# A change to a kernel

A Trainium2 kernel in raw Bass. Each change is traced through the code before it is run; then its result is given, and at the end why.

## The inputs

From the reference program:

~~~python
D_MODEL = 1024
BATCH = 1
SEQ = 1024
DEPTH = 2
ALPHA = (2 * DEPTH) ** 0.25
BETA = (8 * DEPTH) ** -0.25
N_EVEN = (DEPTH + 1) // 2
N_ODD = DEPTH // 2
CHUNK = 128
A_WIDTH = D_MODEL // 2
A_GROUPS = 4
A_GROUP_DIM = A_WIDTH // A_GROUPS
B_HEADS = 8
B_KV_HEADS = 2
B_HEAD_DIM = (D_MODEL // 2) // B_HEADS
CMP_STRIDE = 16
CMP_BLOCK = 2 * CMP_STRIDE
SEL_BLOCK = 64
N_SELECT = 16
WINDOW = 512
Q_BLOCK = 128
N_BUCKETS = 32
MAX_DISTANCE = 1024
CONV_WIDTH = 31
FFN_HIDDEN = ((8 * D_MODEL // 3 + 255) // 256) * 256
PROJ_WIDTH = 2 * A_WIDTH + B_HEADS * B_HEAD_DIM + 6 * B_KV_HEADS * B_HEAD_DIM + 3 * B_HEADS
NEG_INF = -1e30
FORCE = 1e9
kernel_name = "hybrid_gmlp_nsa_conformer_deepnorm"
~~~

The reference program's inputs, by name, type and shape:

~~~text
x: float32 [1, 1024, 1024]
rel_bias: float32 [32, 8]
hyb_w_in: float32 [1, 1024, 2328]
hyb_w_out: float32 [1, 1024, 1024]
gmlp_ln_g: float32 [1, 512]
gmlp_ln_b: float32 [1, 512]
gmlp_w_s: float32 [1, 4, 128, 128]
gmlp_b_s: float32 [1, 4, 128]
cmp_pe_k: float32 [1, 32, 64]
cmp_w1_k: float32 [1, 2048, 64]
cmp_w2_k: float32 [1, 64, 64]
cmp_pe_v: float32 [1, 32, 64]
cmp_w1_v: float32 [1, 2048, 64]
cmp_w2_v: float32 [1, 64, 64]
conv_w_in: float32 [1, 1024, 2048]
conv_b_in: float32 [1, 2048]
conv_dw_w: float32 [1, 31, 1024]
conv_dw_b: float32 [1, 1024]
conv_ln_g: float32 [1, 1024]
conv_ln_b: float32 [1, 1024]
conv_w_out: float32 [1, 1024, 1024]
conv_b_out: float32 [1, 1024]
ffn_w_gate: float32 [2, 1024, 2816]
ffn_w_up: float32 [2, 1024, 2816]
ffn_w_down: float32 [2, 2816, 1024]
norm_mix_g: float32 [2, 1024]
norm_mix_b: float32 [2, 1024]
norm_ffn_g: float32 [2, 1024]
norm_ffn_b: float32 [2, 1024]
~~~

## The kernel

This version passes the check below. Parts that the changes do not touch are left out, as marked.

~~~python
from contextlib import ExitStack
import numpy as np
import concourse.bass as bass
import concourse.mybir as mybir
from concourse.alu_op_type import AluOpType as ALU
F32 = mybir.dt.float32
F32R = mybir.dt.float32r
BF16 = mybir.dt.bfloat16
ACT = mybir.ActivationFunctionType
P = 128
D = 1024
SEQ = 1024
KT = D // P
TT = SEQ // P
HALF = 512
# ... lines 16 to 20 left out
HEADS = 8
KV_HEADS = 2
G = HEADS // KV_HEADS
# ... lines 24 to 27 left out
N_CMP = SEQ // CMP_STRIDE - 1
# ... lines 29 to 39 left out
FG = FT // 2
CONV_W = 31
PAD = CONV_W - 1
PE_TAPS = 7
DVE_TAPS = CONV_W - PE_TAPS
RING = 6
RAWS = 2
# ... lines 47 to 51 left out
class Chunk:
    def __init__(self, slot, raw, number, landed, before):
        self.slot, self.raw, self.number, self.landed, self.before = slot, raw, number, landed, before
        self.used = before + 1
class Stream:
    def __init__(self):
        self.count, self.uses, self.landed = 0, [0] * RING, [0] * RAWS
    def take(self, slots, dmas=1):
        out = []
        for slot in slots:
            raw = self.count % RAWS
            self.landed[raw] += 16 * dmas
            self.count += 1
            out.append(Chunk(slot, raw, self.count, self.landed[raw], self.uses[slot]))
            self.uses[slot] += 1
        return out
    def loop(self, slots, trips):
        first = self.take(slots)
        for _ in range(trips - 1):
            self.take(slots)
        per = len(slots)
        assert per % RAWS == 0 and len(set(slots)) == per
        def trip(n):
            return [Chunk(c.slot, c.raw, per * n + c.number, (16 * per // RAWS) * n + c.landed, n + c.before)
                    for c in first]
# ... lines 77 to 89 left out
    return r
GROUP_COUNT = {"w_out": KT // 2, "ffn0": FG, "conv_out": KT // 2, "ffn1": FG}
NORM_OF = {"w_out": 1, "ffn0": 2, "conv_out": 3, "ffn1": 4}
UNITS = [(i, kv) for kv in range(KV_HEADS) for i in range(TT)]
def window(i):
# ... lines 95 to 101 stand in the diff
        first = len(steps)
        steps += [(u, j * P, P, "sel", j) for j in range(i + 1)]
        k0, nk = window(i)
        steps += [(u, SEQ + j * P, P, "win", k0 // P + j) for j in range(nk // P)]
        steps.append((u, SEQ + WINDOW + P, min(N_CMP, 8 * i + 7), "cmp", 0))
        of.append((first, len(steps)))
    return steps, of
STEPS, STEPS_OF = key_tiles()
def attention_order():
    def softmax(u):
        out = []
        for g in range(G):
            out += [("logits", u, g)] + ([("norm", u, g - 1)] if g else [])
        return out + [("norm", u, G - 1)]
    order = softmax(0)
    for u in range(len(UNITS)):
        nxt = softmax(u + 1) if u + 1 < len(UNITS) else []
        first, last = STEPS_OF[u]
        m, n = 0, last - first
        for k in range(n):
            order.append(("step", u, first + k))
            to = min(len(nxt), -(-len(nxt) * (k + 1) // max(1, n - LEAD)))
# ... lines 124 to 128 left out
    return order + [("out", len(UNITS) - 1, 0)]
def build(nc, a):
    ring = plan()
    at, here = {}, [(nc.sbuf_base + 63) // 64 * 64]
    def sb(name, shape, dt=F32, offset=None):
        size = int(np.prod(shape[1:])) * (2 if dt == BF16 else 4)
        if offset is None:
            offset = here[0]
            here[0] += (size + 31) // 32 * 32
        assert offset + size <= nc.sbuf_usable_end, name
        at[name] = offset
        return nc.alloc_sbuf_tensor_at(name, shape, dt, offset=offset)
    resid = sb("resid", [P, TT, D])
    xt_hi = sb("xt_hi", [P, KT, SEQ], F32R)
    xt_lo = sb("xt_lo", [P, KT, SEQ], F32R)
    wt_hi = sb("wt_hi", [P, RING, D], F32R)
    wt_lo = sb("wt_lo", [P, RING, D], F32R)
    wt_raw = sb("wt_raw", [P, RAWS, D])
    ident = sb("ident", [P, P])
    ident_b = sb("ident_b", [P, P], BF16)
    ones_m = sb("ones_m", [P, P])
# ... lines 150 to 157 stand in the diff
    v_stats = sb("v_stats", [P, TT, 6])
    w2 = sb("w2", [P, 2, DH])
    pe_col = sb("pe_col", [P, 2, CMP_BLOCK])
    hid = sb("hid", [P, 2, 64])
    pe_bias = sb("pe_bias", [P, 2])
    row_ok = sb("row_ok", [P, 1])
    q_t = sb("q_t", [P, 4, SEQ])
    ks = sb("ks", [P, KV_HEADS, 2, SEQ], F32R)
    vg = sb("vg", [P, TT, VG])
    cr = sb("cr", [P, 2, SEQ])
    low = sb("low", [P, 2, G, 3])
    den = sb("den", [P, 2, G, 3])
    inv = sb("inv", [P, 2, G, 3])
    kc = sb("kc", [P, KV_HEADS, 64], F32R)
    vc = sb("vc", [64, KV_HEADS, DH])
    o = at["q_t"]
# ... lines 174 to 179 left out
    u_act = sb("u_act", [P, SEQ], F32, o + 10240)
    o = at["vg"]
# ... lines 182 to 184 left out
    rows = sb("rows", [40, P], F32, o + 5152)
    qs = sb("qs", [P, 2, 2, G, P], F32R, at["cr"])
    o = at["resid"]
    mix_a = sb("mix_a", [P, GROUPS, SEQ], F32, o)
    v_tok = sb("v_tok", [P, TT, A_WIDTH], F32, o + 16384)
# ... lines 190 to 199 stand in the diff
    gate_act = sb("gate_act", [P, SEQ], F32, misc + 16384)
    h_f = sb("h_f", [P, SEQ], F32, misc + 20480)
    ln_g = sb("ln_g", [P, D], F32, misc + 33792)
    ln_b = sb("ln_b", [P, D], F32, misc + 37888)
    acc = sb("acc", [P, KT, SEQ], F32, misc)
    taps = sb("taps", [P, KT, CONV_W], F32, misc + 32768)
# ... lines 206 to 212 stand in the diff
    tap_w = sb("tap_w", [P, CONV_W + 1], F32, at["wt_hi"] + 4 * D * 4 + 2 * PE_TAPS * P * 4)
    diag = sb("diag", [P, 2, PE_TAPS, P], F32, at["wt_hi"] + 4 * D * 4)
    ps = nc.alloc_psum_tensor("ps", [P, 8, HALF], F32)
    def sem(*names):
        made = [nc.alloc_semaphore(n) for n in names]
        return made if len(made) > 1 else made[0]
    def sems(name, keys):
        return {k: nc.alloc_semaphore(f"{name}_{k}") for k in keys}
    x_in, w_in, w_used = sems("x_in", range(TT)), sems("w_in", range(RAWS)), sems("w_used", range(RING))
    w_hi, w_lo = sem("w_hi", "w_lo")
# ... lines 223 to 229 stand in the diff
    vg_done, vg_out, feat_act, feat_dve = sem("vg_done", "vg_out", "feat_act", "feat_dve")
    u_mul, mix_done, mix_add, a_hi, a_lo, gates_ok = sem("u_mul", "mix_done", "mix_add", "a_hi", "a_lo", "gates_ok")
    cmp_done, cmp_act, cmp_dve = sem("cmp_done", "cmp_act", "cmp_dve")
    qs_ok, s_done, s_min, p_exp, p_norm = sem("qs_ok", "s_done", "s_min", "p_exp", "p_norm")
    pt_done, pt_copied, pv_done, o_hi, o_lo = sem("pt_done", "pt_copied", "pv_done", "o_hi", "o_lo")
    y_done, y_free = sems("y_done", GROUP_COUNT), sems("y_free", GROUP_COUNT)
    silu_done, h_prod, h_hi, h_lo = (sems(n, range(DEPTH)) for n in ("silu_done", "h_prod", "h_hi", "h_lo"))
    tap_in, tap_t, tap_ok, outb_in, outb_ok = sem("tap_in", "tap_t", "tap_ok", "outb_in", "outb_ok")
    glu_sig, glu_free, conv_v, pad_ok = sem("glu_sig", "glu_free", "conv_v", "pad_ok")
    diag_ok, part_done, part_added, tap_w_ok = sem("diag_ok", "part_done", "part_added", "tap_w_ok")
    mean_ok, cen, sq_ok, sq_used, var_sd, nrm, act_ok, act_hi, act_lo = sem(
        "mean_ok", "cen", "sq_ok", "sq_used", "var_sd", "nrm", "act_ok", "act_hi", "act_lo")
    out_done = sem("out_done")
# ... lines 243 to 246 left out
    def tile_cols(t):
        return slice(t * P, (t + 1) * P)
    def raw(c):
        return wt_raw[:, c.raw, :]
    def load_chunk(sp, c, pieces):
        if not (isinstance(c.number, int) and c.number <= RAWS):
            sp.wait_ge(w_lo, c.number - RAWS)
        for dst, src in pieces:
            sp.dma_start(dst, src).then_inc(w_in[c.raw], 16)
    def split_hi(act, c):
        act.wait_ge(w_in[c.raw], c.landed)
        if not (isinstance(c.before, int) and c.before == 0):
            act.wait_ge(w_used[c.slot], c.before)
        nc.scalar.copy(wt_hi[:, c.slot, :], raw(c)).then_inc(w_hi, 1)
    def split_lo(dve, c):
        dve.wait_ge(w_hi, c.number)
        nc.vector.tensor_tensor(wt_lo[:, c.slot, :], raw(c), wt_hi[:, c.slot, :], ALU.subtract).then_inc(w_lo, 1)
    def feature_product(pe, c, b):
        pe.wait_ge(w_lo, c.number)
        for k in range(KT):
            hi, lo = wt_hi[:, c.slot, tile_cols(k)], wt_lo[:, c.slot, tile_cols(k)]
            for n, (w, x) in enumerate(((hi, xt_hi), (hi, xt_lo), (lo, xt_hi))):
                for h in range(2):
                    last = nc.tensor.matmul(ps[:, b + h, :], w, x[:, k, h * HALF:(h + 1) * HALF],
                                            start=(k == 0 and n == 0), stop=(k == KT - 1 and n == 2))
        last.then_inc(w_used[c.slot], 1)
    def token_product(pe, name, cs, left, group, turn=False):
        pe.wait_ge(w_lo, cs[1].number)
        for t in range(TT):
            for h in range(2):
                q = 2 * t + h
                pe.wait_ge(y_free[name], 16 * group + (q + 1))
                cols_h = slice(h * HALF, (h + 1) * HALF)
                for j, c in enumerate(cs):
                    lh, ll = (x[:, tile_cols(t)] for x in left[j])
                    rh, rl = wt_hi[:, c.slot, cols_h], wt_lo[:, c.slot, cols_h]
# ... lines 283 to 288 left out
                if q < 15:
                    last.then_inc(y_done[name], 1)
            if turn and t >= 2:
                turn_tile(pe, NORM_OF[name], t - 2)
        if turn:
# ... lines 294 to 306 stand in the diff
            ins.then_inc(v_step, 1)
        steps_of_v[0] += len(made)
        dve.wait_ge(v_step, steps_of_v[0])
    def turn_tile(pe, event, t):
        if event == 0:
            pe.wait_ge(x_in[t], 16)
        else:
            pe.wait_ge(ln_done, TT * (event - 1) + t + 1)
        if t >= 2:
            pe.wait_ge(turned_lo, TT * event + t - 1)
        for k in range(KT):
            last = nc.tensor.transpose(ps[:, 2 * (t % 2) + k // 4, tile_cols(k % 4)], resid[:, t, tile_cols(k)], ident[:])
# ... lines 319 to 321 left out
    def turn_hi(act, event, t):
        act.wait_ge(turned, TT * event + t + 1)
        nc.scalar.copy(xt_hi[:, :, tile_cols(t)], turned_view(t)).then_inc(turned_hi, 1)
    def turn_lo(dve, event, t):
        dve.wait_ge(turned_hi, TT * event + t + 1)
        nc.vector.tensor_tensor(xt_lo[:, :, tile_cols(t)], turned_view(t), xt_hi[:, :, tile_cols(t)],
                                ALU.subtract).then_inc(turned_lo, 1)
    def scale_tile(act, t):
# ... lines 330 to 378 stand in the diff
        def par(dst, src):
            pool.dma_start(dst, src).then_inc(par_in, 16)
        par(ws[:], a["gmlp_w_s"].rearrange("g t s -> t g s"))
        par(rbias[:], a["rel_bias"])
        par(onehot[:], a["bucket_onehot"])
        for dst, name, n in ((gmlp_g[:], "gmlp_ln_g", A_WIDTH), (gmlp_b[:], "gmlp_ln_b", A_WIDTH),
                             (gmlp_bs[:], "gmlp_b_s", A_WIDTH)):
            src = bass.AP(a[name].tensor, 0, [[0, P], [1, n]])
            par(dst.rearrange("p g t -> p (g t)") if name == "gmlp_b_s" else dst, src)
        for kv, n in enumerate("kv"):
            for h in range(2):
                par(pe_row[kv * CMP_BLOCK:(kv + 1) * CMP_BLOCK, h * DH:(h + 1) * DH], a[f"cmp_pe_{n}"])
                par(w2[h * DH:(h + 1) * DH, kv, :], a[f"cmp_w2_{n}"])
        r = 0
        for n, k in (("conv_b_in", 2 * KT), ("conv_dw_b", KT)):
            par(rows[r:r + k, :], a[n].rearrange("(k p) -> k p", p=P))
            r += k
        par(rows[r:r + KT, :], a["conv_ln_g"].rearrange("(k p) -> k p", p=P))
        par(rows[r + KT:r + 2 * KT, :], a["conv_ln_b"].rearrange("(k p) -> k p", p=P))
    def norm_params(sp, name):
        layer, kind = divmod(NORM_OF[name] - 1, 2)
        for dst, n in ((ln_g, "g"), (ln_b, "b")):
            src = bass.AP(a[f"norm_{('mix', 'ffn')[kind]}_{n}"].tensor, layer * D, [[0, P], [1, D]])
            sp.dma_start(dst[:], src).then_inc(ln_in, 16)
    def ffn_loads(sp, layer):
        wg, wu, wd = (a[n][layer] for n in ("ffn_w_gate", "ffn_w_up", "ffn_w_down"))
        def columns(c, w, f):
            load_chunk(sp, c, [(raw(c).rearrange("p (k n) -> p k n", k=KT),
                                w[:, bass.ds(f * P, P)].rearrange("(k p) n -> p k n", p=P))])
        def down(c, f):
            load_chunk(sp, c, [(raw(c), wd[bass.ds(f * P, P), :])])
# ... lines 410 to 417 left out
        sp.wait_ge(ln_done, TT * (2 * layer + 1))
# ... lines 419 to 430 left out
    def sync_program(sp):
        def v_chunk(j):
            c, src = ring["v"][j], w_in_ap[2 * j * P:(2 * j + 2) * P, A_WIDTH:2 * A_WIDTH]
            load_chunk(sp, c, [(raw(c).rearrange("p (k n) -> p k n", k=2), src.rearrange("(k p) n -> p k n", p=P))])
        for t in range(TT):
            sp.dma_start(resid[:, t, :], a["x"][tile_cols(t), :]).then_inc(x_in[t], 16)
# ... lines 437 to 440 left out
        for j, c in enumerate(ring["vg"]):
            nk = min(3, KT - 3 * j)
            dst = raw(c)[:, 0:nk * VG].rearrange("p (k n) -> p k n", k=nk)
# ... lines 444 to 447 left out
        for n, (c, col) in enumerate(zip(ring["feat"], FEATURE_COLS)):
            load_chunk(sp, c, [(raw(c).rearrange("p (k n) -> p k n", k=KT),
                                w_in_ap[:, col:col + P].rearrange("(k p) n -> p k n", p=P))])
# ... lines 451 to 456 left out
        sp.wait_ge(bias_out, 16)
        sp.wait_ge(a_lo, GROUPS)
        for h0 in (0, G):
            if h0:
                sp.wait_ge(cmp_done, 3)
# ... lines 462 to 476 stand in the diff
        with sp.Fori(0, KT // 2) as n:
            for j, c in enumerate(ring["conv_in"](n)):
                src = a["conv_w_in"][:, bass.ds((j % 2) * D + (2 * n + j // 2) * P, P)]
                load_chunk(sp, c, [(raw(c).rearrange("p (k n) -> p k n", k=KT), src.rearrange("(k p) n -> p k n", p=P))])
        for k, c in enumerate(ring["conv_out"]):
            load_chunk(sp, c, [(raw(c), a["conv_w_out"][tile_cols(k), :])])
        ffn_loads(sp, 1)
        for t in range(TT):
            sp.wait_ge(ln_done, 3 * TT + t + 1)
            sp.dma_start(a["out"][tile_cols(t), :], resid[:, t, :]).then_inc(out_done, 16)
        sp.wait_ge(out_done, 16 * TT)
    def ffn_pe(pe, layer):
        name = f"ffn{layer}"
        def gate(c, f):
            if not (isinstance(f, int) and f == 0):
                pe.wait_ge(silu_done[layer], f)
            feature_product(pe, c, 0)
        def up(c, f):
            if not (isinstance(f, int) and f == 0):
                pe.wait_ge(h_prod[layer], f)
            feature_product(pe, c, 2)
        def down(cs, group, turn=False):
            pe.wait_ge(h_lo[layer], 2 * group + 2)
            token_product(pe, name, cs, [(h_hi_t[:, j], h_lo_t[:, j]) for j in range(2)], group, turn)
# ... lines 501 to 514 left out
        down(ring[name + "_last"], FG - 1, turn=layer == 0)
    def attention_pe(pe):
        def logits(u, g, branch):
            i, kv = UNITS[u]
            piece = (u * G + g) * 2 + branch
# ... lines 520 to 522 left out
            if piece >= 2:
                pe.wait_ge(s_min, 3 * ((piece - 2) // 2) + (1 if branch == 0 else 3))
            qh, ql = qs[:, u % 2, 0, g, :], qs[:, u % 2, 1, g, :]
            k0, nk = (0, (i + 1) * P) if branch == 0 else window(i)
            for c0 in range(0, nk, HALF):
                n = min(HALF, nk - c0)
                out, keys = ps[:, b + c0 // HALF, 0:n], ks[:, kv, branch, k0 + c0:k0 + c0 + n]
# ... lines 530 to 538 left out
                last = nc.tensor.matmul(out, ql, kc[:, kv, 0:n], start=False, stop=True)
            last.then_inc(s_done, 1)
        def turn(s):
            u, col, n, _, _ = STEPS[s]
            if s == STEPS_OF[u][0]:
                pe.wait_ge(p_norm, G * (u + 1))
# ... lines 545 to 551 stand in the diff
        def values(s):
            u, _, n, branch, j = STEPS[s]
            _, kv = UNITS[u]
            copied(s)
            if s == STEPS_OF[u][0] and u >= 2:
                pe.wait_ge(o_lo, 2 * (u - 1))
# ... lines 558 to 560 left out
            nc.tensor.matmul(ps[half, 7, :], v, probs_t[s % BUFS][0:n], start=(s == STEPS_OF[u][0]),
                             stop=(s == STEPS_OF[u][1] - 1)).then_inc(pv_done, 1)
        for what, u, n in attention_order():
# ... lines 564 to 566 left out
            elif what == "step":
                turn(n)
                if n >= LAG:
                    values(n - LAG)
        for n in range(len(STEPS) - LAG, len(STEPS)):
            values(n)
    def tensor_program(pe):
# ... lines 574 to 577 left out
        for g in range(GROUPS):
            nc.tensor.transpose(ps[:, 4, tile_cols(g)], ws[:, g, :], ident[:]).then_inc(small_t, 1)
        nc.tensor.transpose(ps[:, 5, 0:40], rows[:], ident[0:40, 0:40]).then_inc(small_t, 1)
        nc.tensor.transpose(ps[:, 5, 64:128], pe_row[:], ident[0:64, 0:64]).then_inc(small_t, 1)
# ... lines 582 to 669 left out
        pe.wait_ge(o_lo, 2 * len(UNITS))
        pe.wait_ge(a_lo, GROUPS)
        def out_product(name):
            for n in range(GROUP_COUNT[name]):
                if name == "conv_out":
                    pe.wait_ge(act_lo, 2 * n + 2)
                token_product(pe, name, ring[name][2 * n:2 * n + 2],
                              [(xt_hi[:, k], xt_lo[:, k]) for k in (2 * n, 2 * n + 1)], n,
                              turn=n == GROUP_COUNT[name] - 1)
        pe.wait_ge(tap_in, 16)
        for k in range(KT):
            last = nc.tensor.transpose(ps[:, 0, k * 32:k * 32 + CONV_W], tap_rows[:, tile_cols(k)], ident[0:CONV_W, 0:CONV_W])
        last.then_inc(tap_t, 1)
        out_product("w_out")
        ffn_pe(pe, 0)
        conv = ring["conv_in"]
        def values_and_gates(T, c):
            if not (isinstance(T, int) and T == 0):
# ... lines 688 to 702 stand in the diff
            for h in range(2):
                ins = nc.tensor.matmul(ps[:, 6 + h, :], ones_m[:], acc[:, T:T + 1, h * HALF:(h + 1) * HALF]
                                       if isinstance(T, int) else acc[:, bass.ds(T, 1), h * HALF:(h + 1) * HALF],
                                       start=first, stop=last)
            if last:
                ins.then_inc(mean_ok, 1)
        def conv_trip(n):
            c = conv(n)
            for j in range(2):
                T = 2 * n + j
                values_and_gates(T, c[2 * j:2 * j + 2])
                if isinstance(T, int):
                    if T >= 1:
                        tap_products(T - 1, (j + 1) % 2)
                else:
                    mean_share(T - 2)
                    tap_products(T - 1, (j + 1) % 2)
        conv_trip(0)
        values_and_gates(2, conv(1)[0:2])
        mean_share(0, first=True)
        tap_products(1, 1)
        values_and_gates(3, conv(1)[2:4])
        mean_share(1)
# ... lines 726 to 733 stand in the diff
            for h in range(2):
                last = nc.tensor.matmul(ps[:, 2 + h, :], ones_m[:], square[:, k % 2, h * HALF:(h + 1) * HALF],
                                        start=(k == 0), stop=(k == KT - 1))
            last.then_inc(sq_used, 1)
        out_product("conv_out")
        ffn_pe(pe, 1)
    def ffn_act(act, layer):
        name = f"ffn{layer}"
        def silu(c, f):
            act.wait_ge(w_used[c.slot], c.used)
            if not (isinstance(f, int) and f == 0):
                act.wait_ge(h_prod[layer], f)
            nc.scalar.activation(gate_act[:], banks(0), ACT.Silu).then_inc(silu_done[layer], 1)
# ... lines 747 to 755 left out
        def trip(n, more):
# ... lines 757 to 764 left out
            if more:
# ... lines 766 to 772 left out
    def turned_probs(s):
        return ps[0:STEPS[s][2], 4 + s % BUFS, :].rearrange("p (g q) -> p g q", q=P)
    def unit_out(u):
        return ps[(u % 2) * DH:(u % 2 + 1) * DH, 7, :].rearrange("p (t r q) -> p r t q", r=2, q=P)
    def attention_act(act):
        for what, u, n in attention_order():
# ... lines 779 to 785 stand in the diff
                    nc.scalar.activation(part, part, ACT.Exp, bias=low[:, u % 2, n, b:b + 1], scale=-1.0,
                                         accum_out=den[:, u % 2, n, b:b + 1]).then_inc(p_exp, 1)
            elif what == "step":
                keys = STEPS[n][2]
                act.wait_ge(pt_done, n + 1)
                if n >= BUFS:
                    act.wait_ge(pv_done, n - BUFS + 1)
                nc.scalar.copy(probs_t[n % BUFS][0:keys], turned_probs(n)).then_inc(pt_copied, 1)
            elif what == "out":
                act.wait_ge(pv_done, STEPS_OF[u][1])
                out = unit_out(u)
                for r in range(2):
                    nc.scalar.copy(xt_hi[r * DH:(r + 1) * DH, 4 + 2 * kv:6 + 2 * kv, tile_cols(i)], out[:, r]).then_inc(o_hi, 1)
    def scalar_program(act):
        for t in range(TT):
            turn_hi(act, 0, t)
# ... lines 802 to 806 left out
        act.dma_start(a["bias_scratch"], bias_row[:].unsqueeze(1).broadcast_to([HEADS, P, BIAS_ROW])).then_inc(bias_out, 16)
# ... lines 808 to 816 left out
        nc.scalar.activation(v_rstd[:], v_mean[:, :, 1], ACT.Sqrt, bias=eps_c[:, 0:1]).then_inc(v_sd, 1)
# ... lines 818 to 840 left out
        for kv in range(2):
# ... lines 842 to 844 left out
            nc.scalar.activation(hid[:, kv, 0:N_CMP], ps[:, kv, 0:N_CMP], ACT.Gelu_apprx_tanh,
                                 bias=pe_bias[:, kv:kv + 1]).then_inc(cmp_act, 1)
# ... lines 847 to 853 left out
        def out_act(name, done, following):
            cs = ring[name]
            for k in range(KT):
                if done <= k < 6:
                    split_hi(act, cs[k])
                if name == "w_out":
                    act.wait_ge(x_in[k], 32)
# ... lines 861 to 867 stand in the diff
        for c in ring["conv_in"](0):
            split_hi(act, c)
        norm_act(act, "ffn0")
        def conv_trip(n, more):
            c, nxt = ring["conv_in"](n), ring["conv_in"](n + 1) if more else None
            for j in range(2):
                act.wait_ge(w_used[c[2 * j + 1].slot], c[2 * j + 1].used)
                if not (isinstance(n, int) and 2 * n + j == 0):
                    act.wait_ge(glu_free, 2 * n + j)
                act.nop()
                nc.scalar.activation(glu_g[:], banks(2), ACT.Sigmoid,
                                     bias=cols[:, bass.ds(2 * n + (KT + j), 1)]).then_inc(glu_sig, 1)
                if more:
# ... lines 881 to 887 left out
        for k in range(KT):
# ... lines 889 to 891 left out
            nc.scalar.activation(square[:, k % 2, :], acc[:, k, :], ACT.Square).then_inc(sq_ok, 1)
# ... lines 893 to 895 left out
        nc.scalar.activation(conv_rs[:], banks(2), ACT.Sqrt, bias=eps_c[:, 0:1]).then_inc(var_sd, 1)
        for k in range(KT):
            act.wait_ge(nrm, k + 1)
            nc.scalar.activation(acc[:, k, :], acc[:, k, :], ACT.Silu, scale=cols[:, 3 * KT + k:3 * KT + k + 1],
                                 bias=cols[:, 4 * KT + k:4 * KT + k + 1]).then_inc(act_ok, 1)
# ... lines 901 to 906 left out
    def ffn_dve(dve, layer):
        name = f"ffn{layer}"
        def prod(c, f):
# ... lines 910 to 913 left out
            nc.vector.tensor_tensor(h_f[:], banks(2), gate_act[:], ALU.mult).then_inc(h_prod[layer], 1)
        def lo(f, j):
            dve.wait_ge(h_hi[layer], f + 1)
            nc.vector.tensor_tensor(h_lo_t[:, j, :], h_f[:], h_hi_t[:, j, :], ALU.subtract).then_inc(h_lo[layer], 1)
        dve.sem_inc(y_free[name], 4)
# ... lines 919 to 924 left out
        def trip(n, more):
# ... lines 926 to 928 left out
            for q in range(16):
                add_bank(dve, name, c[2], n, q)
# ... lines 931 to 934 left out
            if more:
# ... lines 936 to 943 left out
    def attention_dve(dve):
        for what, u, n in attention_order():
            i, kv = UNITS[u]
            par = u % 2
            if what == "logits":
                g, h = n, kv * G + n
                k0, nk = window(i)
                nc_ = min(N_CMP, 8 * i + 7)
                if g == 0 and u >= 2:
# ... lines 953 to 959 stand in the diff
                    dve.wait_ge(s_done, piece + 1)
                    s = banks(b)
                    todo = [(1, pr[:, 0:(i + 1) * P], s[:, 0:(i + 1) * P], nbias[:, h, SEQ - (i + 1) * P:SEQ])]
                    if branch:
                        c0 = SEQ - P - P * i + CMP_BLOCK - 1
                        todo = [(2, pr[:, WIN0:WIN0 + nk], s[:, 0:nk], nbias[:, h, SEQ - nk:SEQ]),
                                (0, pr[:, CMP0:CMP0 + nc_], s[:, HALF + P:HALF + P + nc_],
                                 nbias[:, h, c0:c0 + CMP_STRIDE * (nc_ - 1) + 1:CMP_STRIDE])]
                    for col, out, logit, bias in todo:
                        nc.vector.tensor_tensor_reduce(out, logit, bias, 1.0, 3.0e38, ALU.add, ALU.min,
                                                       low[:, par, g, col:col + 1]).then_inc(s_min, 1)
            elif what == "norm":
                g, h = n, kv * G + n
                k0, nk = window(i)
                nc_ = min(N_CMP, 8 * i + 7)
                r = inv[:, par, g, :]
                dve.wait_ge(p_exp, 3 * (u * G + g) + 3)
                v_wait(dve, nc.vector.reciprocal(r, den[:, par, g, :]))
                if u == 0 and g == 0:
                    dve.wait_ge(gates_ok, 1)
# ... lines 980 to 986 stand in the diff
            elif what == "out":
                out = unit_out(u)
                for r in range(2):
                    dve.wait_ge(o_hi, 2 * u + 2)
                    to = (slice(r * DH, (r + 1) * DH), slice(4 + 2 * kv, 6 + 2 * kv), tile_cols(i))
                    nc.vector.tensor_tensor(xt_lo[to], out[:, r], xt_hi[to], ALU.subtract).then_inc(o_lo, 1)
    def vector_program(dve):
# ... lines 994 to 1003 left out
        for n, src in enumerate((ps[0:HEADS, 6, 0:third], ps[0:HEADS, 7, 0:third], ps[0:HEADS, 5, P:P + third])):
            nc.vector.tensor_scalar(bias_row[:, n * third:(n + 1) * third], src, -1.0, None, ALU.mult).then_inc(small_c, 1)
        for c in ring["vg"][:2]:
            split_lo(dve, c)
        for t in range(TT):
            dve.wait_ge(v_gelu, t + 1)
            v_wait(dve, nc.vector.bn_stats(v_stats[:, t, :], v_tok[:, t, :]))
            nc.vector.bn_aggr(v_mean[:, t, :], v_stats[:, t, :]).then_inc(v_mv, 1)
# ... lines 1012 to 1014 left out
        v_wait(dve, nc.vector.reciprocal(v_rstd[:], v_rstd[:]))
        dve.wait_ge(bias_out, 16)
        for t in range(TT):
# ... lines 1018 to 1023 left out
            v_wait(dve, nc.vector.tensor_scalar(x, x, v_mean[:, t, 0:1], v_rstd[:, t:t + 1], ALU.subtract, ALU.mult))
            v_wait(dve, nc.vector.tensor_tensor(x, x, gmlp_g[:], ALU.mult))
            nc.vector.tensor_tensor(x, x, gmlp_b[:], ALU.add).then_inc(v_norm, 1)
# ... lines 1027 to 1030 left out
        for g in range(GROUPS):
            for h in range(2):
                n = 2 * g + h
                dve.wait_ge(mix_done, n + 1)
                nc.vector.tensor_tensor(mix_a[:, g, h * HALF:(h + 1) * HALF].rearrange("p (m t) -> p m t", t=P),
                                        ps[:, 4 + n % 4, :].rearrange("p (m t) -> p m t", t=P),
                                        gmlp_bs[:, g:g + 1, :].broadcast_to([P, 4, P]), ALU.add).then_inc(mix_add, 1)
        for n in range(2, F_Q):
            dve.wait_ge(feat_act, n + 1)
            if n < F_U:
                for kv in range(KV_HEADS):
                    last = nc.vector.tensor_tensor(ks[DH:P, kv, n - 2, :], banks(2 * (n % 2))[kv * DH:(kv + 1) * DH, :],
                                                   ks[0:DH, kv, n - 2, :], ALU.subtract)
                last.then_inc(feat_dve, 1)
            else:
# ... lines 1046 to 1048 left out
                nc.vector.tensor_tensor(x, x, u_act[:], ALU.mult).then_inc(u_mul, 1)
            if n + 6 < len(feat):
                split_lo(dve, feat[n + 6])
        for g in range(GROUPS):
            dve.wait_ge(a_hi, g + 1)
            nc.vector.tensor_tensor(xt_lo[:, g, :], mix_a[:, g, :], xt_hi[:, g, :], ALU.subtract).then_inc(a_lo, 1)
        for kv in range(KV_HEADS):
            dve.wait_ge(cmp_act, 5 + kv)
            nc.vector.tensor_tensor(kc[DH:P, kv, :], ps[kv * DH:(kv + 1) * DH, 4, 0:64], kc[0:DH, kv, :],
                                    ALU.subtract).then_inc(cmp_dve, 1)
# ... lines 1059 to 1062 left out
        nc.vector.tensor_copy(taps[:], ps[:, 0, 0:KT * 32].rearrange("p (k j) -> p k j", j=32)[:, :, 0:CONV_W]).then_inc(tap_ok, 1)
        def out_dve(name, done, following, added=0):
            cs = ring[name]
            if name == "w_out":
                dve.sem_inc(y_free[name], 4)
            for c in cs[done:2]:
                split_lo(dve, c)
            for t in range(TT):
                if name == "w_out":
                    dve.wait_ge(scaled, t + 1)
                for q in range(max(added, 2 * t), 2 * t + 2):
                    add_bank(dve, name, cs[1], 0, q)
                if max(2, done) <= t + 2 < 6:
                    split_lo(dve, cs[t + 2])
            for n in (1, 2):
                for c in (cs[6:] if n == 1 else following[:2]):
                    split_lo(dve, c)
                for q in range(16):
                    add_bank(dve, name, cs[2 * n + 1], n, q)
            for c in following[2:]:
                split_lo(dve, c)
            norm_dve(dve, name, cs[7])
        out_dve("w_out", 0, ring["ffn0_first"])
        ffn_dve(dve, 0)
        for c in ring["conv_in"](0):
# ... lines 1088 to 1100 stand in the diff
                                    ALU.add).then_inc(part_added, 1)
        def conv_trip(n, more):
            c, nxt = ring["conv_in"](n), ring["conv_in"](n + 1) if more else None
            for j in range(2):
                dve.wait_ge(glu_sig, 2 * n + (j + 1))
                if not (isinstance(n, int) and n == 0):
                    dve.wait_ge(part_done, 2 * n + (j - 1))
                nc.vector.scalar_tensor_tensor(out=conv_x[:, j, PAD:], in0=banks(0),
                                               scalar=cols[:, bass.ds(2 * n + j, 1)], in1=glu_g[:],
                                               op0=ALU.add, op1=ALU.mult).then_inc(glu_free, 1)
                if more:
                    split_lo(dve, nxt[2 * j])
                    split_lo(dve, nxt[2 * j + 1])
                nc.vector.tensor_copy(tap_w[:, 0:CONV_W].unsqueeze(1), taps[:, bass.ds(2 * n + j, 1), :]).then_inc(tap_w_ok, 1)
# ... lines 1115 to 1123 stand in the diff
            conv_trip(n, True)
        conv_trip(KT // 2 - 1, False)
        add_part(KT - 1, 1)
        dve.wait_ge(mean_ok, 1)
        for k in range(KT):
            nc.vector.tensor_tensor(acc[:, k, :], acc[:, k, :], banks(6), ALU.subtract).then_inc(cen, 1)
# ... lines 1130 to 1132 left out
        dve.sem_inc(y_free["conv_out"], 4)
        dve.wait_ge(outb_ok, TT)
        dve.wait_ge(var_sd, 1)
        v_wait(dve, nc.vector.reciprocal(conv_rs[:], conv_rs[:]))
        added = 0
        for k in range(KT + 1):
            if k < KT:
                nc.vector.tensor_tensor(acc[:, k, :], acc[:, k, :], conv_rs[:], ALU.mult).then_inc(nrm, 1)
            if k:
                dve.wait_ge(act_hi, k)
                nc.vector.tensor_tensor(xt_lo[:, k - 1, :], acc[:, k - 1, :], xt_hi[:, k - 1, :], ALU.subtract).then_inc(act_lo, 1)
            if k >= 3:
                for _ in range(2):
                    add_bank(dve, "conv_out", ring["conv_out"][1], 0, added)
# ... lines 1147 to 1149 left out
        norm_dve(dve, "ffn1", ring["ffn1_last"][1], turn=False)
    def pool_program(pool):
# ... lines 1152 to 1156 left out
        g_wait(nc.gpsimd.memset(ident[:], 0.0))
        nc.gpsimd.affine_select(out=ident[:], in_=ident[:], compare_op=ALU.not_equal, fill=1.0, base=0,
                                pattern=[[-1, P]], channel_multiplier=1).then_inc(const_ok, 1)
        pool.wait_ge(const_ok, 1)
        nc.gpsimd.memset(eps_c[:], EPS).then_inc(const_ok, 1)
        pool.wait_ge(const_ok, 2)
        load_small(pool)
        g_wait(nc.gpsimd.tensor_copy(ident_b[:], ident[:]))
# ... lines 1165 to 1175 left out
        def causal(kv):
            pool.wait_ge(nb_in[kv], 16)
            x = nbias[:, kv * G:(kv + 1) * G, SEQ - P:]
            nc.gpsimd.affine_select(out=x, in_=x, compare_op=ALU.is_ge, fill=BIG, base=0,
                                    pattern=[[0, G], [-1, P]], channel_multiplier=1).then_inc(nb_ok, 1)
# ... lines 1181 to 1184 left out
        for u, (i, kv) in enumerate(UNITS):
            if u >= 2:
                pool.wait_ge(s_done, 2 * G * (u - 1))
            for r in range(2):
                src = q_t[r * DH:(r + 1) * DH, 2 * kv:2 * kv + 2, tile_cols(i)]
# ... lines 1190 to 1192 left out
                for half in range(2):
                    ins = nc.gpsimd.tensor_tensor(dst[half * DH:(half + 1) * DH, 1, r], src,
                                                  dst[r * DH:(r + 1) * DH, 0, r], ALU.subtract)
# ... lines 1196 to 1202 left out
        pool.wait_ge(ln_done, 2 * TT)
        nc.gpsimd.memset(conv_x[:, 0, 0:PAD], 0.0).then_inc(pad_ok, 1)
        pool.wait_ge(pad_ok, 1)
        nc.gpsimd.memset(conv_x[:, 1, 0:PAD], 0.0).then_inc(pad_ok, 1)
        pool.wait_ge(pad_ok, 2)
        g_wait(nc.gpsimd.memset(ones_m[:], 1.0 / D))
# ... lines 1209 to 1216 stand in the diff
            pool.wait_ge(w_used[c.slot], c.used)
        diagonals(0)
        diagonals(1)
        pool.wait_ge(outb_in, 16)
        for t in range(TT):
# ... lines 1222 to 1228 stand in the diff
        def _(sp):
            sync_program(sp)
        @block.scalar
        def _(act):
            scalar_program(act)
# ... lines 1234 to 1242 left out
def bucket_onehot():
    n = np.maximum(np.arange(SEQ - 1, SEQ - 1 - BIAS_ROW, -1), 0)
# ... lines 1245 to 1250 left out
def kernel(**inputs):
# ... lines 1252 to 1261 left out
    aps["out"] = nc.dram_tensor("out_y", [SEQ, D], F32, kind="ExternalOutput").ap()
# ... lines 1263 to 1266 left out
~~~

## The check

Each version is built for the chip and then run in the instruction-level simulator with its race detector on. The run must end, and the outputs must be finite and agree with the reference within bounds. A version can fail by a data race, a semaphore race, a deadlock, NaN or inf, wrong values, a read of memory that it has not written, or a refusal by the build. The simulator fills memory that was never written with NaN and refuses most reads of bytes that still belong to an earlier tile. The race detector takes semaphore waits and drains, with what follows from them, as order. Queue order serves between TensorE's matmuls and transposes, except in the row-tile case below; on another engine it does not order a compute instruction's write after an earlier compute instruction's read, whatever the distance. It also counts as data races, when nothing orders them, two engines on one PSUM bank and 32-partition quadrant, reads included; two matmuls from different row tiles of one tiling mode into one bank and quadrant; and two Pool instructions in which different Q7 cores both read or both write the same 16 partitions, the cores being counted from each operand's start partition. A wait on an engine's compute instruction covers its earlier compute instructions. Most reads of SBUF or PSUM bytes last written under another tensor's name are refused, padding included.

## Change 1, to the kernel above

~~~diff
--- before.py
+++ after.py
@@ -95,7 +95,7 @@
     return max(0, i - WINDOW // P) * P, min(WINDOW // P + 1, i + 1) * P
 LAG = 2
 BUFS = LAG + 1
-LEAD = 2
+LEAD = 3
 def key_tiles():
     steps, of = [], []
     for u, (i, _) in enumerate(UNITS):
@@ -150,8 +150,9 @@
     far_mask = sb("far_mask", [P, P], BF16)
     cols = sb("cols", [P, 40])
     eps_c = sb("eps_c", [P, 1])
-    stats = sb("stats", [P, 2, 6])
-    mv = sb("mv", [P, 2, 2])
+    sums = sb("sums", [P, 2, 2])
+    neg_mean = sb("neg_mean", [P, 2])
+    sq_sum = sb("sq_sum", [P, 2])
     rstd = sb("rstd", [P, 2])
     v_mean = sb("v_mean", [P, TT, 2])
     v_rstd = sb("v_rstd", [P, TT])
@@ -190,10 +191,11 @@
     w1 = sb("w1", [P, 2, CMP_BLOCK, DH], F32, o + 16384)
     nbias = sb("nbias", [P, HEADS, SEQ], F32, o)
     WIN0, CMP0 = SEQ, SEQ + WINDOW + P
-    probs = sb("probs", [P, 2, G, CMP0 + 64], F32, at["wt_hi"])
+    probs_o = sb("probs", [P, 2, G, CMP0 + 64], F32, at["wt_hi"] + G * P * 4)
+    probs = [probs_o[:, (u + 1) % 2] for u in range(2)]
     assert all((u - i) % 2 == 0 for u, (i, _) in enumerate(UNITS))
-    probs_t = [sb("probs_t0", [P, G, P]), sb("probs_t1", [P, G, P], F32, at["wt_hi"] + 2 * G * (CMP0 + 64) * 4),
-               probs[:, 0, :, SEQ - P:SEQ]]
+    probs_t = [sb("probs_t0", [P, G, P]), sb("probs_t1", [P, G, P], F32, at["wt_hi"]),
+               probs[0][:, :, SEQ - P:SEQ]]
     misc = at["q_t"]
     h_hi_t = sb("h_hi_t", [P, 2, SEQ], F32R, misc)
     h_lo_t = sb("h_lo_t", [P, 2, SEQ], F32R, misc + 8192)
@@ -206,7 +208,7 @@
     conv_x = sb("conv_x", [P, 2, PAD + SEQ], F32, misc + 33792)
     glu_g = sb("glu_g", [P, SEQ], F32, misc + 42240)
     out_b = sb("out_b", [P, D], F32, misc + 46336)
-    tap_rows = sb("tap_rows", [CONV_W, D], F32, misc + 46336)
+    tap_rows = sb("tap_rows", [CONV_W, D], F32, misc + 45056)
     square = sb("square", [P, 2, SEQ], F32, misc + 42240)
     conv_rs = sb("conv_rs", [P, SEQ], F32, misc + 33792)
     tap_sum = sb("tap_sum", [P, 2, SEQ], F32, at["wt_lo"] + 4 * D * 4)
@@ -223,7 +225,7 @@
     par_in, const_ok, small_t, small_c, ws_ok = sem("par_in", "const_ok", "small_t", "small_c", "ws_ok")
     bias_out, nb_ok, w1_in = sem("bias_out", "nb_ok", "w1_in")
     nb_in = sems("nb_in", range(KV_HEADS))
-    ln_in, ln_mv, ln_sd, ln_done = sem("ln_in", "ln_mv", "ln_sd", "ln_done")
+    ln_in, ln_mean, ln_sq, ln_sd, ln_done = sem("ln_in", "ln_mean", "ln_sq", "ln_sd", "ln_done")
     turned, turned_hi, turned_lo, scaled = sem("turned", "turned_hi", "turned_lo", "scaled")
     v_step, g_step = sem("v_step", "g_step")
     v_done, v_gelu, v_mv, v_sd, v_norm = sem("v_done", "v_gelu", "v_mv", "v_sd", "v_norm")
@@ -294,13 +296,17 @@
             turn_tile(pe, NORM_OF[name], TT - 2)
             turn_tile(pe, NORM_OF[name], TT - 1)
             pe.wait_ge(turned_lo, TT * (NORM_OF[name] + 1))
-    def add_bank(dve, name, c, group, q):
+    def add_bank(dve, name, c, group, q, total=None):
         if q < 15:
             dve.wait_ge(y_done[name], 15 * group + (q + 1))
         else:
             dve.wait_ge(w_used[c.slot], c.used)
         r = resid[:, q // 2, (q % 2) * HALF:(q % 2 + 1) * HALF]
-        nc.vector.tensor_tensor(r, r, ps[:, 4 + q % 4, :], ALU.add).then_inc(y_free[name], 1)
+        if total is None:
+            nc.vector.tensor_tensor(r, r, ps[:, 4 + q % 4, :], ALU.add).then_inc(y_free[name], 1)
+        else:
+            nc.vector.tensor_tensor_reduce(r, r, ps[:, 4 + q % 4, :], 1.0, 0.0, ALU.add, ALU.add,
+                                           total).then_inc(y_free[name], 1)
     steps_of_v = [0]
     def v_wait(dve, *made):
         for ins in made:
@@ -330,49 +336,43 @@
         nc.scalar.mul(resid[:, t, :], resid[:, t, :], ALPHA).then_inc(scaled, 1)
     def norm_act(act, name, turn=True):
         e = NORM_OF[name]
-        for t in range(TT + 1):
+        for t in range(TT + 2):
             if t < TT:
-                b = t % 2
-                act.wait_ge(ln_mv, TT * (e - 1) + t + 1)
+                b, n = t % 2, TT * (e - 1) + t
+                act.wait_ge(ln_mean, n + 1)
                 if t >= 2:
-                    act.wait_ge(ln_done, TT * (e - 1) + t - 1)
-                nc.scalar.activation(rstd[:, b:b + 1], mv[:, b, 1:2], ACT.Sqrt, bias=eps_c[:, 0:1]).then_inc(ln_sd, 1)
-            if t and turn:
-                turn_hi(act, e, t - 1)
-                scale_tile(act, t - 1)
+                    act.wait_ge(ln_done, n - 1)
+                nc.scalar.activation(gate_act[:], resid[:, t, :], ACT.Square, bias=neg_mean[:, b:b + 1],
+                                     accum_out=sq_sum[:, b:b + 1]).then_inc(ln_sq, 1)
+                act.wait_ge(ln_sq, n + 1)
+                nc.scalar.activation(rstd[:, b:b + 1], sq_sum[:, b:b + 1], ACT.Sqrt, bias=eps_c[:, 0:1],
+                                     scale=1.0 / D).then_inc(ln_sd, 1)
+            if t >= 2 and turn:
+                turn_hi(act, e, t - 2)
+                scale_tile(act, t - 2)
     def norm_dve(dve, name, c, turn=True):
         e = NORM_OF[name]
         for t in range(TT + 2):
             if t < TT:
-                x, m = resid[:, t, :], mv[:, t % 2, :]
-                add_bank(dve, name, c, GROUP_COUNT[name] - 1, 2 * t)
-                add_bank(dve, name, c, GROUP_COUNT[name] - 1, 2 * t + 1)
+                b = t % 2
+                for h in range(2):
+                    add_bank(dve, name, c, GROUP_COUNT[name] - 1, 2 * t + h, sums[:, b, h:h + 1])
                 dve.wait_ge(y_free[name], 4 + 16 * (GROUP_COUNT[name] - 1) + 2 * t + 2)
-                nc.vector.bn_stats(stats[:, 0, :], x[:, 0:HALF]).then_inc(v_step, 1)
-                nc.vector.bn_stats(stats[:, 1, :], x[:, HALF:D]).then_inc(v_step, 1)
+                nc.vector.tensor_scalar(neg_mean[:, b:b + 1], sums[:, b, 0:1], sums[:, b, 1:2], -1.0 / D,
+                                        ALU.add, ALU.mult).then_inc(ln_mean, 1)
+            if 1 <= t <= TT:
+                b, x, n = (t - 1) % 2, resid[:, t - 1, :], TT * (e - 1) + t - 1
+                if t == 1:
+                    dve.wait_ge(ln_in, 32 * e)
+                dve.wait_ge(ln_sd, n + 1)
+                nc.vector.reciprocal(rstd[:, b:b + 1], rstd[:, b:b + 1]).then_inc(v_step, 1)
+                dve.wait_ge(ln_mean, n + 1)
+                nc.vector.scalar_tensor_tensor(out=x, in0=x, scalar=neg_mean[:, b:b + 1], in1=ln_g[:],
+                                               op0=ALU.add, op1=ALU.mult).then_inc(v_step, 1)
                 steps_of_v[0] += 2
-                stats_at = steps_of_v[0]
-            if 1 <= t <= TT:
-                b = (t - 1) % 2
-                dve.wait_ge(ln_sd, TT * (e - 1) + t)
-                nc.vector.reciprocal(rstd[:, b:b + 1], rstd[:, b:b + 1]).then_inc(v_step, 1)
-                steps_of_v[0] += 1
-                root_at = steps_of_v[0]
-            if t < TT:
-                dve.wait_ge(v_step, stats_at)
-                nc.vector.bn_aggr(m, stats[:]).then_inc(ln_mv, 1)
-            if 1 <= t <= TT:
-                y = resid[:, t - 1, :]
-                dve.wait_ge(v_step, root_at)
-                nc.vector.scalar_tensor_tensor(out=y, in0=y, scalar=rstd[:, b:b + 1], in1=ln_b[:],
+                dve.wait_ge(v_step, steps_of_v[0])
+                nc.vector.scalar_tensor_tensor(out=x, in0=x, scalar=rstd[:, b:b + 1], in1=ln_b[:],
                                                op0=ALU.mult, op1=ALU.add).then_inc(ln_done, 1)
-            if t < TT:
-                if t == 0:
-                    dve.wait_ge(ln_in, 32 * e)
-                dve.wait_ge(ln_mv, TT * (e - 1) + t + 1)
-                nc.vector.scalar_tensor_tensor(out=x, in0=x, scalar=m[:, 0:1], in1=ln_g[:],
-                                               op0=ALU.subtract, op1=ALU.mult).then_inc(v_step, 1)
-                steps_of_v[0] += 1
             if t >= 2 and turn:
                 turn_lo(dve, e, t - 2)
     def load_small(pool):
@@ -462,15 +462,17 @@
             src = bass.AP(a["bias_scratch"].tensor, h0 * P * BIAS_ROW + P - 1,
                           [[BIAS_ROW - 1, P], [P * BIAS_ROW, G], [1, SEQ]])
             sp.dma_start(nbias[:, h0:h0 + G, :], src).then_inc(nb_in[h0 // G], 16)
-        sp.wait_ge(o_lo, 2 * len(UNITS))
-        sp.wait_ge(pv_done, len(STEPS))
-        sp.wait_ge(p_norm, G * len(UNITS))
+        sp.wait_ge(s_min, 3 * G * len(UNITS))
+        sp.dma_start(tap_rows[:], a["conv_dw_w"]).then_inc(tap_in, 16)
+        for k in range(TT):
+            sp.dma_start(resid[:, k, :], a["x"][tile_cols(k), :]).then_inc(x_in[k], 16)
+        sp.wait_ge(pt_done, STEPS_OF[-2][1])
         for k, c in enumerate(ring["w_out"]):
+            if k == 1:
+                sp.wait_ge(pv_done, len(STEPS))
             load_chunk(sp, c, [(raw(c), w_out_ap[tile_cols(k), :])])
-            sp.dma_start(resid[:, k, :], a["x"][tile_cols(k), :]).then_inc(x_in[k], 16)
             if k == 1:
                 norm_params(sp, "w_out")
-                sp.dma_start(tap_rows[:], a["conv_dw_w"]).then_inc(tap_in, 16)
         sp.wait_ge(tap_ok, 1)
         sp.dma_start(out_b[:], bass.AP(a["conv_b_out"].tensor, 0, [[0, P], [1, D]])).then_inc(outb_in, 16)
         ffn_loads(sp, 0)
@@ -545,7 +547,7 @@
             if s >= BUFS:
                 copied(s - BUFS)
             for g in range(G):
-                last = nc.tensor.transpose(ps[0:n, 4 + s % BUFS, tile_cols(g)], probs[:, u % 2, g, col:col + n], ident[:])
+                last = nc.tensor.transpose(ps[0:n, 4 + s % BUFS, tile_cols(g)], probs[u % 2][:, g, col:col + n], ident[:])
             last.then_inc(pt_done, 1)
         def copied(s):
             pe.wait_ge(pt_copied, s + 1)
@@ -688,15 +690,18 @@
                 pe.wait_ge(glu_free, T)
             feature_product(pe, c[0], 0)
             feature_product(pe, c[1], 2)
-        def tap_products(T, m):
+        def tap_products(T, m, count=PE_TAPS):
             if not (isinstance(T, int) and T == 0):
                 pe.wait_ge(part_added, T)
             pe.wait_ge(diag_ok, T + 1)
             pe.wait_ge(glu_free, T + 1)
-            for j in range(PE_TAPS):
+            for j in range(count):
+                if j == PE_TAPS:
+                    pe.wait_ge(diag_ok, KT + 1)
+                place = diag[:, (m + j // PE_TAPS) % 2, j % PE_TAPS, :]
                 for h in range(2):
-                    last = nc.tensor.matmul(ps[:, 4 + h, :], diag[:, m, j, :], conv_x[:, m, h * HALF + j:(h + 1) * HALF + j],
-                                            start=(j == 0), stop=(j == PE_TAPS - 1))
+                    last = nc.tensor.matmul(ps[:, 4 + h, :], place, conv_x[:, m, h * HALF + j:(h + 1) * HALF + j],
+                                            start=(j == 0), stop=(j == count - 1))
             last.then_inc(part_done, 1)
         def mean_share(T, first=False, last=False):
             pe.wait_ge(part_added, T + 1)
@@ -726,8 +731,8 @@
         tap_products(2, 0)
         with pe.Fori(2, KT // 2) as n:
             conv_trip(n)
+        tap_products(KT - 1, 1, 2 * PE_TAPS)
         mean_share(KT - 2)
-        tap_products(KT - 1, 1)
         mean_share(KT - 1, last=True)
         for k in range(KT):
             pe.wait_ge(sq_ok, k + 1)
@@ -779,7 +784,7 @@
             i, kv = UNITS[u]
             if what == "logits":
                 k0, nk = window(i)
-                pr = probs[:, u % 2, n]
+                pr = probs[u % 2][:, n]
                 for b, part in ((1, pr[:, 0:(i + 1) * P]), (2, pr[:, WIN0:WIN0 + nk]),
                                 (0, pr[:, CMP0:CMP0 + min(N_CMP, 8 * i + 7)])):
                     act.wait_ge(s_min, 3 * (u * G + n) + {1: 1, 2: 2, 0: 3}[b])
@@ -861,7 +866,7 @@
                     scale_tile(act, k)
             for c in cs[6:] + following:
                 split_hi(act, c)
-        act.wait_ge(pt_done, len(STEPS))
+        act.wait_ge(pv_done, len(STEPS))
         out_act("w_out", 0, ring["ffn0_first"])
         norm_act(act, "w_out")
         ffn_act(act, 0)
@@ -953,7 +958,7 @@
                     dve.wait_ge(pt_done, STEPS_OF[u - 2][1])
                 if i == 0 and g == 0:
                     dve.wait_ge(nb_ok, kv + 1)
-                pr = probs[:, par, g]
+                pr = probs[par][:, g]
                 for branch in range(2):
                     piece = (u * G + g) * 2 + branch
                     b = 2 * (piece % 2)
@@ -980,7 +985,7 @@
                 v_wait(dve, nc.vector.tensor_tensor(r, r, vg[:, i, 2 * P + 3 * h:2 * P + 3 * h + 3], ALU.mult))
                 if i == 0:
                     v_wait(dve, nc.vector.tensor_tensor(r[:, 0:1], r[:, 0:1], row_ok[:], ALU.mult))
-                pr = probs[:, par, g]
+                pr = probs[par][:, g]
                 for col, part in ((1, pr[:, 0:(i + 1) * P]), (2, pr[:, WIN0:WIN0 + nk]), (0, pr[:, CMP0:CMP0 + nc_])):
                     last = nc.vector.tensor_scalar(part, part, r[:, col:col + 1], None, ALU.mult)
                 last.then_inc(p_norm, 1)
@@ -1088,13 +1093,13 @@
             split_lo(dve, c)
         norm_dve(dve, "ffn0", ring["ffn0_last"][1])
         dve.wait_ge(pad_ok, 2)
-        def tap(n, m, j):
+        def tap(n, m, j, first):
             out, x, w = tap_sum[:, m, :], conv_x[:, m, j:j + SEQ], tap_w[:, j:j + 1]
-            if j == PE_TAPS:
+            if j == first:
                 nc.vector.tensor_scalar(out, x, w, tap_w[:, CONV_W:], ALU.mult, ALU.add).then_inc(conv_v, 1)
             else:
                 nc.vector.scalar_tensor_tensor(out=out, in0=x, scalar=w, in1=out, op0=ALU.mult, op1=ALU.add).then_inc(conv_v, 1)
-            dve.wait_ge(conv_v, 2 * DVE_TAPS * n + (DVE_TAPS * m + j - PE_TAPS + 1))
+            dve.wait_ge(conv_v, 2 * DVE_TAPS * n + (DVE_TAPS * m + j - first + 1))
         def add_part(T, m):
             dve.wait_ge(part_done, T + 1)
             nc.vector.tensor_tensor(acc[:, bass.ds(T, 1), :], tap_sum[:, m:m + 1, :], banks(4).unsqueeze(1),
@@ -1115,9 +1120,10 @@
                 nc.vector.tensor_copy(tap_w[:, CONV_W:], cols[:, bass.ds(2 * n + (2 * KT + j), 1)]).then_inc(tap_w_ok, 1)
                 dve.wait_ge(tap_w_ok, 4 * n + (2 * j + 2))
                 dve.wait_ge(glu_free, 2 * n + (j + 1))
-                for m in range(PE_TAPS, CONV_W):
-                    tap(n, j, m)
-                    if m == PE_TAPS + 8 and not (isinstance(n, int) and 2 * n + j == 0):
+                first = PE_TAPS if more or j == 0 else 2 * PE_TAPS
+                for m in range(first, CONV_W):
+                    tap(n, j, m, first)
+                    if m == first + 8 and not (isinstance(n, int) and 2 * n + j == 0):
                         add_part(2 * n + (j - 1), 1 - j)
         conv_trip(0, True)
         with dve.Fori(1, KT // 2 - 1) as n:
@@ -1209,8 +1215,9 @@
         def diagonals(T):
             if T >= 2:
                 pool.wait_ge(part_done, T - 1)
+            tap0 = 0 if T < KT else PE_TAPS
             nc.gpsimd.tensor_tensor(diag[:, T % 2], ident[:].unsqueeze(1).broadcast_to([P, PE_TAPS, P]),
-                                    taps[:, T, 0:PE_TAPS].unsqueeze(2).broadcast_to([P, PE_TAPS, P]),
+                                    taps[:, min(T, KT - 1), tap0:tap0 + PE_TAPS].unsqueeze(2).broadcast_to([P, PE_TAPS, P]),
                                     ALU.mult).then_inc(diag_ok, 1)
             pool.wait_ge(diag_ok, T + 1)
         for c in ring["ffn0_last"]:
@@ -1222,7 +1229,7 @@
             pool.wait_ge(scaled, 2 * TT + t + 1)
             nc.gpsimd.tensor_tensor(resid[:, t, :], resid[:, t, :], out_b[:], ALU.add).then_inc(outb_ok, 1)
             pool.wait_ge(outb_ok, t + 1)
-        for T in range(2, KT):
+        for T in range(2, KT + 1):
             diagonals(T)
     with nc.Block() as block:
         @block.sync
~~~

### Trace

1. Hunks in order.
   - `LEAD` goes from 2 to 3.
   - `stats`/`mv` become `sums`, `neg_mean`, `sq_sum`.
   - `probs` moves up 2048 bytes and its halves swap; `probs_t1` moves to the start of `wt_hi`; `probs_t[2]` stays a slice of `probs[0]`.
   - `tap_rows` moves to misc+45056.
   - `ln_mv` becomes `ln_mean` and `ln_sq`; `add_bank` gains `total`; `norm_act` and `norm_dve` are rewritten, with `gate_act` as scratch.
   - The sync program loads `tap_rows`, `resid` and the first `w_out` chunk earlier.
   - `tap_products` gains `count`; the last tile gives 14 taps to the PE; `diagonals` runs to T=8.
   - The activation queue waits `pv_done` instead of `pt_done`.

2. LEAD. Unit i=0 has 3 steps. `max(1, n - LEAD)` is 1 under either value, so its order is unchanged. Unit i=7 has 8+5+1=14 steps and the divisor goes from 12 to 11. Logits of u+1 need `pt_done` of unit u-1, which lies earlier in the order. No cycle appears.

3. Norm, vector side. `tensor_tensor_reduce(r, r, ps[...], 1.0, 0.0, ALU.add, ALU.add, total)` has one PSUM input and matches the form used in the logits. For t=0 the wait on `y_free` covers both sums before `neg_mean` = (s0+s1)·(-1/D). `sums[:, b]` is rewritten at t+2; trip t+1 has waited `ln_mean, n + 1`, so the old read is over. `neg_mean[:, b]` is rewritten at t+2, after the `ln_sd` wait (ScalarE's read) and the `v_step` wait (VectorE's read). The Trainium skill's VectorE page says the per-op DRAIN does not make a same-engine read-after-write safe; these waits order the pairs here.

4. Norm, scalar side. Square writes `gate_act` and `sq_sum`, `ln_sq` is awaited, then Sqrt reads with scale 1/D. That is the variance plus eps. At t>=2, `ln_done, n - 1` frees `rstd[b]`. `gate_act` lies at misc+16384..20480. For w_out that is `ks`, whose reads precede `pv_done`. For conv_out it is `acc[:, 4]`, whose last VectorE read precedes `ln_mean`. Nothing reads the squares. `ln_in` is now awaited at t=1, before the first use of `ln_g`.

5. Does the later `turn_hi(t - 2)` close a cycle? Vector trip t=4 ends with `turn_lo(2)`, which needs ScalarE trip 4, whose Square needs `ln_mean` of tile 4, given earlier in that vector trip. PE `turn_tile(2)` follows token tile 4 and needs `ln_done` of tile 2, given in vector trip 3, and `turned_lo` of tile 0, given in trip 2. At t=8 and 9 there is no Square. It drains.

6. Taps. `diagonals(8)` waits `part_done` 7, meaning T=6 has finished with diag slot 0, and writes taps 7..13 of tile 7. `tap_products(7, 1, 14)` reads slot 1 for j<7, then waits `diag_ok` 9 and reads slot (1+1)%2=0. Increments T=0..8 give 9. Vector taps for the last tile start at 14; the `conv_v` wait is 168+1 for j=14, since 144 + 24 = 168 came before. `add_part(6)` comes at tap 22 and gives `part_added` 7, wanted by both `tap_products(7)` and `mean_share(6)`. This closes.

7. `tap_rows`. From misc: `q_t` 0..16384, `ks` to 32768, `vg` (8·280·4=8960) to 41728, `cr`/`qs` to 49920. The new range 45056..49152 lies inside `qs`. The load waits `s_min` = 3·4·16 = 192, so every logits matmul has read `qs`. `resid` shares bytes with `nbias`, whose last readers are those same 192 reductions. Both early loads are ordered.

8. `probs` layout, as offsets from `wt_hi`. `wt_hi` is 0..24576, `wt_lo` to 49152, raw 0 is 49152..53248, raw 1 is 53248..57344. `probs_t1` is 0..2048. `probs[1]` is 2048..29696 and `probs[0]` is 29696..57344, a row of one g being 1728·4=6912 bytes. `probs_t[2]` is columns 896..1023 of `probs[0]`: for g=3 that is 29696+20736+3584 = 54016..54528, inside raw 1. Raw 0 holds none of it (g=2 is at 47104..47616). The weights split into `wt_hi` slot 0 now wait for `pv_done`, so `probs_t1` is safe.

9. First `w_out` chunk. `sp.wait_ge(pt_done, STEPS_OF[-2][1])` ends the reads of unit 14's probabilities, but not the use of `probs_t[2]`: `probs_t[s % BUFS]` serves unit 15's 14 steps too. Those are ordered only by `pv_done`, awaited at `if k == 1`. So which raw buffer does k=0 use? `raw = self.count % RAWS`. The plan's lines are left out; the loads count the chunks. `v_chunk(j)` takes 256 of 1024 rows: 4. `nk = min(3, KT - 3 * j)`: 3. Features: 2 into `cr`, 2 into `ks` (`n - 2`), 4 groups of u, 4 tiles of `q_t`: 12. The sum is 19, and 19 % 2 = 1. Chunk 0 of `w_out` would go to raw 1.

10. Consequence. `load_chunk` for number 20 waits `w_lo` 18, long met, and the DMA writes all of 53248..57344. Meanwhile ScalarE writes `nc.scalar.copy(probs_t[n % BUFS]...)` and the PE's `values` read bytes 54016..54528 for unit 15 steps with s%3=2, among 14 consecutive steps. Neither is ordered with the DMA. Chunk 1, in raw 0, gets the `pv_done` wait that it does not need. Had the count been even, k=0 would hit the clear raw 0 and the wait would guard raw 1. The wait's place suggests that arrangement was meant, so an unseen extra chunk would rescue it; no printed load shows one.

11. Weighing. Norm, taps, `tap_rows` and `resid` close on printed waits. The remaining fault is the first `w_out` load into raw 1 while `probs_t[2]` is still in use, a DMA against ScalarE writes and PE reads. It would be met in the last attention unit as a data race, ahead of any wrong value. The uncertainty is the unprinted plan. Forecast: a data race on `wt_raw` against `probs_t[2]`.

Verdict before the run: it fails with a data race (chance of passing: 38 in 100).

### Result

The version failed with a data race.

~~~text
RaceCondition: Single-core race (core 0)
WRITE(wt_raw_54) without proper synchronization with prior op READ(probs_98) which is PE instruction #2537, but this WRITE is only synchronized with PE instructions through #2536. The current op is SDMA packets on HWDGE queue of SP (qSPDynamicHW) engines 0,1,2,3,4,5,6,7,8,9,10,11,12,13,14,15 (#45 on engine 0).
Prior Instruction I-7958 :  PE Matmult wait:S[pt_copied]>=132 out=[dt.float32@ps_set+3584:[[4096, 64], [1, 512]]] in=[dt.float32@probs_98_set+7808:[[13824, 128], [1728, 4], [1, 128]], dt.float32@vg_75_set+1592:[[2240, 128], [1, 64]]] start_tensor_calc=False stop_tensor_calc=False tile_size=(128, 64) tile_position=(0, 0)  update:S[pv_done]++1
Current Instruction I-190 :  SP DMACopy wait:S[w_lo]>=18 out=[dt.float32@wt_raw_54_set+1024:[[2048, 128], [1, 1024]]] in=[dt.float32@in_hyb_w_out_set:[[1024, 128], [1, 1024]]] queue=qSPDynamicHW mode=Copy oob_is_err=True cce_op=AluOpType.bypass single_packet=False ant_dge_precooked=True  update:S[w_in_1]+=16
~~~

## Trying a fix

Steps 9 and 10 found it: the current DMA waits `w_lo` 18, so it is chunk 20 in raw 1, and the prior Matmult reads `probs_t[2]` for step 131. The `pt_done` wait stops just before it. Loading chunk 21 (raw 0) first keeps an early load; chunk 20 needs `pv_done`.

~~~diff
--- before.py
+++ after.py
@@ -468,9 +468,10 @@
             sp.dma_start(resid[:, k, :], a["x"][tile_cols(k), :]).then_inc(x_in[k], 16)
         sp.wait_ge(pt_done, STEPS_OF[-2][1])
-        for k, c in enumerate(ring["w_out"]):
-            if k == 1:
+        for k in (1, 0, *range(2, KT)):
+            c = ring["w_out"][k]
+            if k == 0:
                 sp.wait_ge(pv_done, len(STEPS))
             load_chunk(sp, c, [(raw(c), w_out_ap[tile_cols(k), :])])
-            if k == 1:
+            if k == 0:
                 norm_params(sp, "w_out")
         sp.wait_ge(tap_ok, 1)
~~~

Raw 0 then loads after unit 14's last transpose and holds no byte of `probs_t[2]`; raw 1 and `norm_params`, which overlaps `vg`, follow `pv_done`. Swapping the two loads leaves each `w_in` count intact, and chunk 21 waits only `w_lo` 19, given before attention. The risk left is a second fault in the norm or the 14 taps, never reached so far, perhaps against a left-out line. A pass is the likelier outcome. Chance of passing: 73 in 100.

The patched version passed the check.

The pass confirms the cure: the raw 0 chunk loads early, and the raw 1 chunk and `norm_params` follow `pv_done`; the patched version was not run on a chip. It gives up only the early load of the first `w_out` chunk, and the second takes that place. Keeping the loop's order with the `pv_done` wait ahead of k=0 would do too, but then no chunk loads early. The pass also covers norm and taps, though no run tested either alone.

## Why change 1 failed

A DMA that writes bytes still in use as a buffer must be ordered, by waits and drains and what follows from them, after the last read and the last write of those bytes by compute instructions; `pt_done` counts transposes, while `values` trails `turn` by `LAG`. The rule comes from the code and the check. Before the change, `pv_done` for all steps stood ahead of the loop. The Trainium skill's overview adds that engines run in parallel and synchronise only through semaphores, so a chip could be harmed too (not run).

The trace in hindsight. Steps 8 to 10 decided it. Step 9's count of 19 came from printed loads, with the plan and some feature lines left out; the run settles that doubt, and with it step 10's idea of an unseen extra chunk.

Step 11 is false in "met in the last attention unit": the reported read is `values(131)`, and unit 14 has steps 121..133 while unit 15 has 134..147. The trace overlooked there that `values` lags `turn` by 2. Step 10's "unit 15 steps with s%3=2" (134, 137, 140, 143, 146) lack order as well, but they are not the pair named.

To carry over. When a buffer is loaded earlier under a weaker wait, check which ring slot each load takes by counting every earlier take, and check whether the waits cover the last read and the last write of those bytes, including consumers that lag behind the signalling instruction.
